# A change to a kernel

A Trainium2 kernel in raw Bass. Each change is traced through the code before it is run; then its result is given, and at the end why.

## The inputs

From the reference program:

~~~python
D_MODEL = 1024
BATCH = 1
SEQ = 256
DEPTH = 2
N_GMLP_GROUPS = 8
GMLP_GROUP_DIM = 64
GMLP_WIDTH = N_GMLP_GROUPS * GMLP_GROUP_DIM
CHUNK = 128
N_SB_HEADS = 8
SB_HEAD_DIM = 64
SB_WIDTH = N_SB_HEADS * SB_HEAD_DIM
SB_BLOCK = 128
EVEN_IN_WIDTH = 2 * GMLP_WIDTH + 3 * SB_WIDTH
EVEN_MIX_WIDTH = GMLP_WIDTH + SB_WIDTH
CONV_WIDTH = D_MODEL
CONV_K = 3
N_GROUPS = 4
EXPERTS_PER_GROUP = 8
N_EXPERTS = N_GROUPS * EXPERTS_PER_GROUP
EXPERT_TOP_K = 2
EXPERT_FF = 512
EPS = 1e-6
N_EVEN = (DEPTH + 1) // 2
N_ODD = DEPTH // 2
kernel_name = "hybrid_gmlp_stickbreak_shortconv_hmoe"
_drawn_inputs = setup_inputs
def setup_inputs(seed: int = 0) -> dict:
    key = jax.random.key(seed)
    ks = jax.random.split(key, 18)
    f32 = jnp.float32
    nrm = lambda k, shape, scale: jax.random.normal(k, shape, f32) * scale
    return {
        "x": jax.random.normal(ks[0], (BATCH, SEQ, D_MODEL), f32),
        "even_w_in": nrm(ks[1], (N_EVEN, D_MODEL, EVEN_IN_WIDTH), D_MODEL ** -0.5),
        "even_w_out": nrm(ks[2], (N_EVEN, EVEN_MIX_WIDTH, D_MODEL), EVEN_MIX_WIDTH ** -0.5),
        "gmlp_w_s": nrm(ks[3], (N_EVEN, N_GMLP_GROUPS, CHUNK, CHUNK), CHUNK ** -0.5),
        "gmlp_b_s": 1.0 + nrm(ks[4], (N_EVEN, N_GMLP_GROUPS, CHUNK), 0.1),
        "gmlp_v_gain": 1.0 + nrm(ks[5], (N_EVEN, N_GMLP_GROUPS, GMLP_GROUP_DIM), 0.05),
        "odd_w_in": nrm(ks[6], (N_ODD, D_MODEL, 3 * CONV_WIDTH), D_MODEL ** -0.5),
        "odd_conv_w": nrm(ks[7], (N_ODD, CONV_K, CONV_WIDTH), CONV_K ** -0.5),
        "odd_w_out": nrm(ks[8], (N_ODD, CONV_WIDTH, D_MODEL), CONV_WIDTH ** -0.5),
        "norm_mix": 1.0 + nrm(ks[9], (DEPTH, D_MODEL), 0.05),
        "norm_ffn": 1.0 + nrm(ks[10], (DEPTH, D_MODEL), 0.05),
        "router_group": nrm(ks[11], (DEPTH, D_MODEL, N_GROUPS), D_MODEL ** -0.5),
        "router_expert": nrm(ks[12], (DEPTH, N_GROUPS, D_MODEL, EXPERTS_PER_GROUP), D_MODEL ** -0.5),
        "w_gate": nrm(ks[13], (DEPTH, N_EXPERTS, D_MODEL, EXPERT_FF), D_MODEL ** -0.5),
        "w_up": nrm(ks[14], (DEPTH, N_EXPERTS, D_MODEL, EXPERT_FF), D_MODEL ** -0.5),
        "w_down": nrm(ks[15], (DEPTH, N_EXPERTS, EXPERT_FF, D_MODEL), EXPERT_FF ** -0.5),
        "norm_final": 1.0 + nrm(ks[16], (D_MODEL,), 0.05),
    }
def setup_inputs(seed=0):
    import zlib
    import numpy as np
    out = dict(_drawn_inputs(seed))
    spreads = {}
    factors = {}
    for name, (base, spread) in spreads.items():
        noise = np.random.default_rng([zlib.crc32(name.encode()), seed]).standard_normal(out[name].shape)
        drawn = base * np.exp(spread * noise) if base else spread * noise
        out[name] = __import__('jax').numpy.asarray(drawn.astype(out[name].dtype))
    for name, factor in factors.items():
        out[name] = (out[name] * factor).astype(out[name].dtype)
    return out
~~~

## The kernel

This version passes the check below. Parts that the changes do not touch are left out, as marked.

~~~python
from contextlib import ExitStack, contextmanager
import concourse.bass as bass
from concourse import mybir
F32 = mybir.dt.float32
F32R = mybir.dt.float32r
I32 = mybir.dt.int32
ALU = mybir.AluOpType
ACT = mybir.ActivationFunctionType
AX_X = mybir.AxisListType.X
P = 128
D = 1024
S = 256
TT = S // P
K = D // P
HK = K // 2
HD = 64
NH = 8
G = 4
EG = 8
NE = G * EG
FF = 512
CAP = 32
NP = P // CAP
FP = FF // NP
DP = D // NP
CONV = 3
EPS = 1e-6
BIG = 1e30
LINEAR = 40.0
RING = 9
LAG = 2
SLOT = 4096
TRI = 3
TRIS = -(-NE // TRI)
TURNS = TRIS - 2
CHUNKS = 2
KC = K // CHUNKS
MAX_MORE = (S - 1) // CAP
MAX_TOTAL = 2 * S // CAP
L_EVEN = 0
EARLY = TURNS * TRI
PER_MOE = 3 * NE - 2
L_MOE = [7, 7 + PER_MOE + 8]
L_ODD = 7 + PER_MOE
L_GAIN = L_MOE[1] + PER_MOE
def trunk(nc, x_in, even_w_in, even_w_out, gmlp_w_s, gmlp_b_s, gmlp_v_gain, odd_w_in, odd_conv_w,
          odd_w_out, norm_mix, norm_ffn, router_group, router_expert, w_gate, w_up, w_down,
          norm_final, out):
    with ExitStack() as ctx:
        def sb(name, cols, dt=F32, rows=P):
            return ctx.enter_context(nc.sbuf_tensor(name, [rows, cols], dt))
        def sem(name):
            return ctx.enter_context(nc.semaphore(name))
        def sb_halves(name, cols, pieces=1):
            with ExitStack() as first:
                halves = [first.enter_context(nc.sbuf_tensor(f"{name}_halves{i}", [P, cols // pieces], F32R))
# ... lines 57 to 59 left out
        x_flat = sb("x", TT * D)
# ... lines 61 to 72 left out
        hT_hi = scr_halves[:, 0:2048].rearrange("p (k t) -> p k t", k=K)
        hT_lo = [w.rearrange("p (k t) -> p k t", k=K) for w in (hn_halves[:, :], scr_halves[:, 2048:4096])]
# ... lines 75 to 84 left out
        PAD = CONV - 1
        ybuf = m[:, 1024:1024 + 4 * (S + PAD)].rearrange("p (j t) -> p j t", j=4)
        cv = m[:, 2056:3080].rearrange("p (j t) -> p j t", j=4)
        used_m = [0]
        def temp(cols):
            at = used_m[0]
            used_m[0] += cols
            assert used_m[0] <= 3080
            return m[:, at:at + cols]
# ... lines 94 to 102 left out
        TAIL = 6
# ... lines 104 to 115 left out
        HALO = NE // 2
        sums = [temp(HALO + NE) for _ in range(2)]
        ident, below, upto, nlin, ones, nones, diag = (sb(n, P) for n in (
            "ident", "below", "upto", "nlin", "ones", "nones", "diag"))
        count = sb("count", S)
        rank32 = sb("rank32", NE)
        eps = sb("eps", 1)
        gains = sb("gains", 4 * K)[:, :].rearrange("p (n k) -> p n k", n=4)
# ... lines 124 to 130 left out
        junk = sb("junk", 16)
        ssq = sb("ssq", TT)
        rstd = sb("rstd", TT)
        ssv = sb("ssv", TT * NH)
        rsv = sb("rsv", TT * NH)
        pos = sb("pos", TT * (NE + 1))
        cw = sb("cw", TT * (NE + 1))
        extra = sb("extra", 2 * NE + 1, I32)
        psum = ctx.enter_context(nc.psum_tensor("psum", [P, 8, 512], F32))
        bank = [psum[:, i, :] for i in range(8)]
        GU, YB, BA, BB = bank[4], bank[5], bank[6], bank[7]
        landed = [sem(f"landed{i}") for i in range(RING)]
        gate_used, out_half = sem("gate_used"), sem("out_half")
        first_landed = [sem(f"first_landed{i}") for i in range(2)]
        early_landed = [sem(f"early_landed{i}") for i in range(2)]
        x_loaded = [sem(f"x_loaded{t}") for t in range(TT)]
        smalls_loaded = [sem(f"smalls_loaded{i}") for i in range(7)]
# ... lines 148 to 153 left out
        x_ready = sem("x_ready")
        std_ready, rstd_ready = sem("std_ready"), sem("rstd_ready")
        hn_dve, hn_act = sem("hn_dve"), sem("hn_act")
        hi_made, lo_made = sem("hi_made"), sem("lo_made")
        w_hi, w_lo = sem("w_hi"), sem("w_lo")
        gate_made, even_hi, even_lo = sem("gate_made"), sem("even_hi"), sem("even_lo")
        mix_made, mix_hi_made, mix_lo_made = sem("mix_made"), sem("mix_hi_made"), sem("mix_lo_made")
        turned, hT_dve, hT_act = sem("turned"), sem("hT_dve"), sem("hT_act")
# ... lines 162 to 172 left out
        o_ready = sem("o_ready")
# ... lines 174 to 186 left out
        def slot(n):
            return ring[:, (n % RING) * SLOT:(n % RING + 1) * SLOT]
        def wide(n):
            return slot(n).rearrange("p (k f) -> p k f", k=K)
        def tall(n):
            return slot(n).rearrange("p (j d) -> p j d", j=4)
        def lo_slot(n):
            return slot_halves[n % RING][:, :]
        def hi_slot(n):
            return lo_slot(n - LAG)
        def used_up(n):
            for l in range(2):
                if L_MOE[l] <= n < L_MOE[l] + PER_MOE:
                    n -= L_MOE[l]
                    if n >= 3 * EARLY:
                        n += 2
                    e, mat = divmod(n, 3)
                    return (gate_used, gu_ready, y_ready)[mat], after(l, e)
            if n < L_MOE[0]:
                return ((q_ready, 2), (k_ready, 2), (vv_ready, 2), (v_ready, 2), (u_ready, 2),
                        (out_half, 1), (o_ready, TT))[n - L_EVEN]
            return ((pc_ready, 2), (ph_ready, 2), (pb_ready, 2), (pc_ready, 4), (ph_ready, 4), (pb_ready, 4),
                    (out_half, 2), (o_ready, 2 * TT + 1))[n - L_ODD]
        def is_split(n):
            return L_EVEN <= n < L_MOE[0] or L_ODD <= n < L_MOE[1]
        def split_number(n):
            return n - L_EVEN if n < L_MOE[0] else L_MOE[0] - L_EVEN + n - L_ODD
        def wait_landed(eng, n, turns=0):
            eng.wait_ge(landed[n % RING], (turns + (n // RING + (n % RING > 0))) * 16)
        @contextmanager
        def further(eng):
            total = eng.value_load(extra[0:1, 2 * NE:2 * NE + 1], min_val=0, max_val=MAX_TOTAL)
            @contextmanager
            def each():
                with eng.Fori(0, NE) as e:
                    blocks = eng.value_load(extra[0:1, bass.ds(e, 1)], min_val=0, max_val=MAX_MORE)
                    before = eng.value_load(extra[0:1, bass.ds(e + NE, 1)], min_val=0, max_val=MAX_TOTAL)
                    with eng.If(blocks > 0):
                        with eng.Fori(0, blocks) as r:
                            yield e, r, before + r + 1
                    eng.nop()
            each.total = total
            with eng.If(total > 0):
                yield each
            eng.nop()
        def after(l, e):
            return e + (NE * l + 1)
        def rest_entry(l, e):
            return L_MOE[l] + 3 * e - 2
        def after_z(l, e):
            return e + ((NE + 1) * l + 2)
# ... lines 238 to 240 left out
        def _(sp):
            def load(n, src, dst):
                sp.dma_start(dst, src).then_inc(landed[n % RING], 16)
            def fill(n, src, dst):
                former = n - RING
                if is_split(former + LAG):
                    former += LAG
                if former >= 0:
                    sp.wait_ge(*used_up(former))
                load(n, src, dst)
            def cols(w, c):
                return w[:, c * 512:(c + 1) * 512].rearrange("(p k) f -> p k f", k=K)
            def outrows(w, r):
                return w[r * 512:(r + 1) * 512, :].rearrange("(j p) d -> p j d", p=P)
            def load_early(l, i):
                w = (w_gate, w_up)[i][l, EARLY].rearrange("(p k) f -> p k f", k=K)
                for half in range(2):
                    sp.dma_start(early[i][half].rearrange("p (k f) -> p k f", k=HK),
                                 w[:, HK * half:HK * (half + 1), :]).then_inc(early_landed[i], 16)
            def expert(l, b, i):
                e = b * TRI + i
# ... lines 262 to 274 left out
            def experts(l):
                for i in range(TRI):
                    expert(l, 0, i)
                if l == 1:
                    sp.wait_ge(o_ready, 2 * TT + 1)
                    load_early(l, 0)
                sp.wait_ge(logits_ready, l + 1)
                load_early(l, 1)
                with sp.Fori(1, TURNS) as b:
                    for i in range(TRI):
                        expert(l, b, i)
                for e in range(EARLY, NE):
                    n = rest_entry(l, e)
                    if e != EARLY:
                        fill(n, w_gate[l, e].rearrange("(p k) f -> p k f", k=K), wide(n))
                        fill(n + 1, w_up[l, e].rearrange("(p k) f -> p k f", k=K), wide(n + 1))
                    fill(n + 2, w_down[l, e].rearrange("(p j) d -> p j d", p=P), tall(n + 2))
                X = xs[l]
                sp.wait_ge(extra_ready, l + 1)
                with further(sp) as each:
                    with each() as (e, r, n):
                        for mat, w in enumerate((w_gate, w_up, w_down)):
                            sp.wait_ge(X[("done", "gate", "gu")[mat]], n)
                            if mat < 2:
                                src = w[l, e].rearrange("(p k) f -> p k f", k=K)
                                dst = xb.rearrange("p (k f) -> p k f", k=K)
                            else:
                                src = w[l, e].rearrange("(p j) d -> p j d", p=P)
                                dst = xb.rearrange("p (j d) -> p j d", j=4)
                            sp.dma_start(dst, src).then_inc(X["landed"], 16)
            def small_loads():
                sp.dma_start(rows[0:24, :], odd_conv_w[0].rearrange("c (j p) -> (c j) p", p=P)).then_inc(smalls_loaded[2], 16)
                sp.dma_start(rows[24:28, :], gmlp_v_gain[0].rearrange("(j a) d -> j (a d)", a=2)).then_inc(smalls_loaded[3], 16)
                for l in range(2):
                    sp.dma_start(rgraw[:, l], router_group[l].rearrange("(p k) g -> p k g", k=K)).then_inc(smalls_loaded[5], 16)
                    sp.dma_start(reraw[:, l], router_expert[l].rearrange("g (p k) e -> p g k e", k=K)).then_inc(smalls_loaded[6], 16)
            for t in range(TT):
                sp.dma_start(x[:, t, :], x_in[0, t * P:(t + 1) * P, :]).then_inc(x_loaded[t], 16)
            sp.dma_start(gains[:, 0:4:2, :], norm_mix.rearrange("n (p k) -> p n k", k=K)).then_inc(smalls_loaded[0], 16)
            sp.dma_start(gains[:, 1:4:2, :], norm_ffn.rearrange("n (p k) -> p n k", k=K)).then_inc(smalls_loaded[1], 16)
            for n, c in enumerate((2, 3, 4, 1, 0)):
                if n == 0:
                    for half in range(2):
                        ks = slice(HK * half, HK * (half + 1))
                        sp.dma_start(wide(L_EVEN)[:, ks, :], cols(even_w_in[0], c)[:, ks, :]).then_inc(first_landed[half], 16)
                    small_loads()
                else:
                    fill(L_EVEN + n, cols(even_w_in[0], c), wide(L_EVEN + n))
            for r in range(2):
                fill(L_EVEN + 5 + r, outrows(even_w_out[0], r), tall(L_EVEN + 5 + r))
            experts(0)
            for n, c in enumerate((2, 4, 0, 3, 5, 1)):
                fill(L_ODD + n, cols(odd_w_in[0], c), wide(L_ODD + n))
            for r in range(2):
                fill(L_ODD + 6 + r, outrows(odd_w_out[0], r), tall(L_ODD + 6 + r))
            experts(1)
# ... lines 331 to 336 left out
        def _(pool):
            steps = [0]
            def link(ins):
                steps[0] += 1
                ins.then_inc(pool_step, 1)
                pool.wait_ge(pool_step, steps[0])
            def ramp(t, base, step, chan, op, fill):
                link(pool.affine_select(out=t[:, :], in_=t[:, :], compare_op=op, fill=fill, base=base,
                                        pattern=[[step, P]], channel_multiplier=chan))
            pool.memset(eps[:, :], EPS)
            pool.memset(ones[:, :], 1.0)
            pool.memset(nones[:, :], -1.0)
            pool.memset(nlin[:, :], -1.0)
            pool.memset(ident[:, :], 0.0)
            pool.memset(below[:, :], 1.0)
            pool.memset(upto[:, :], 1.0)
            pool.memset(diag[:, :], 0.0)
            link(pool.memset(cw[:, :], 0.0))
            ramp(ident, 0, -1, 1, ALU.not_equal, 1.0)
            ramp(below, 0, 1, -1, ALU.is_gt, 0.0)
            ramp(upto, 0, 1, -1, ALU.is_ge, 0.0)
            ramp(diag, 0, 1, -1, ALU.is_gt, -BIG)
            ramp(nlin, 0, -1, 1, ALU.is_ge, 0.0)
            pool.iota(count[:, :], [[1, S]], base=0, channel_multiplier=0, allow_small_or_imprecise_dtypes=True)
            pool.memset(pos[:, :], -1.0)
            link(pool.iota(rank32[:, :], [[-1, NE]], base=NE, channel_multiplier=0,
                           allow_small_or_imprecise_dtypes=True))
            pool.sem_inc(consts_ready, 1)
            for i in (5, 6):
                pool.wait_ge(smalls_loaded[i], 32)
            for l in range(2):
                pool.tensor_copy(rw[:, l, :, 0:G], rgraw[:, l])
                for g in range(G):
                    last = pool.tensor_copy(rw[:, l, :, G + EG * g:G + EG * (g + 1)], reraw[:, l, g])
            last.then_inc(router_ready, 1)
        @block.scalar
        def _(act):
            steps = [0]
            def link(ins):
                steps[0] += 1
                ins.then_inc(act_step, 1)
                act.wait_ge(act_step, steps[0])
            act.wait_ge(consts_ready, 1)
            preloads = [0]
            def preload(func):
                act.activation(junk[:, preloads[0]:preloads[0] + 1], eps[:, 0:1], func)
                preloads[0] += 1
            def weight_hi(n, half):
                c = slice(SLOT // 2 * half, SLOT // 2 * (half + 1))
                if n == L_EVEN:
                    act.wait_ge(first_landed[half], 16)
                else:
                    wait_landed(act, n)
                if n >= LAG:
                    act.wait_ge(*used_up(n - LAG))
                act.activation(hi_slot(n)[:, c], slot(n)[:, c], ACT.Copy).then_inc(w_hi, 1)
            def roots(n):
                preload(ACT.Sqrt)
                for t in range(TT):
                    if n == 0:
                        act.wait_ge(x_loaded[t], 16)
                    else:
                        act.wait_ge(x_ready, TT * (n - 1) + t + 1)
                    link(act.activation(m[:, 0:D], x[:, t, :], ACT.Square, accum_out=ssq[:, t:t + 1]))
                    act.activation(ssq[:, t:t + 1], ssq[:, t:t + 1], ACT.Sqrt, bias=eps[:, 0:1],
                                   scale=1.0 / D).then_inc(std_ready, 1)
            def norm(n):
                if n == 2:
                    weight_hi(L_ODD, 0)
                roots(n)
                if n == 2:
                    weight_hi(L_ODD, 1)
                act.wait_ge(rstd_ready, TT * (n + 1))
                act.activation(hn[:, 1, HK:].rearrange("p k q -> p q k"),
                               x[:, 1, :].rearrange("p (q k) -> p q k", k=K)[:, :, HK:],
                               ACT.Copy, scale=rstd[:, 1:2]).then_inc(hn_act, 1)
                if n == 0:
                    act.wait_ge(smalls_loaded[0], 16)
                    act.wait_ge(smalls_loaded[1], 16)
                    weight_hi(L_EVEN, 0)
                if n % 2 == 0:
                    for j in range(4):
                        act.wait_ge(turned, 4 * n + j + 1)
                        for kk in range(2):
                            k = 2 * j + kk
                            last = act.activation(hT_hi[:, k, :], bank[4 + j][:, kk * S:(kk + 1) * S], ACT.Copy,
                                                  scale=gains[:, n, k:k + 1])
                        last.then_inc(hi_made, 1)
                    if n == 0:
                        weight_hi(L_EVEN, 1)
                    return
                for j in (1, 3):
                    act.wait_ge(turned, 4 * n + j + 1)
                    for kk in range(2):
                        k = 2 * j + kk
                        last = act.activation(hT[:, k, :], bank[4 + j][:, kk * S:(kk + 1) * S], ACT.Copy,
                                              scale=gains[:, n, k:k + 1])
                    last.then_inc(hT_act, 1)
                preload(ACT.Exp)
            def even():
                L = L_EVEN
# ... lines 438 to 491 left out
            def odd():
                L = L_ODD
                def hi(i):
                    for half in range(2):
                        weight_hi(L + i, half)
                def c_copy(s):
                    if s:
                        act.wait_ge(y_made, 2)
                    for j in range(2):
                        act.wait_ge(pc_ready, 2 * s + j + 1)
                        act.activation(cbuf[:, 2 * j:2 * j + 2, :], bank[j][:, :].rearrange("p (j t) -> p j t", j=2),
                                       ACT.Copy).then_inc(pc_taken, 1)
                def mixer_hi(s):
                    for j in range(2):
                        act.wait_ge(mix_made, 2 * s + j + 1)
                        act.activation(mix_hi[1][:, 4 * s + 2 * j:4 * s + 2 * j + 2, :], cv[:, 2 * j:2 * j + 2, :],
                                       ACT.Copy).then_inc(mix_hi_made, 1)
                hi(1)
                c_copy(0)
                hi(2)
                hi(3)
                mixer_hi(0)
                hi(4)
                c_copy(1)
                hi(5)
                hi(6)
                mixer_hi(1)
                hi(7)
# ... lines 520 to 526 left out
            def moe(l):
                act.wait_ge(tops_ready, l + 1)
                for t in range(TT):
                    act.activation(gs[:, t, :], lg[:, t, 0:G], ACT.Exp, bias=gneg[:, t:t + 1], accum_out=gsum[:, t:t + 1])
                    last = act.activation(ex[:, t, :], ml[:, t, 0:NE], ACT.Exp, bias=eneg[:, t:t + 1])
                last.then_inc(exps_ready, 1)
                preload(ACT.Silu)
                with act.Fori(0, TURNS) as b:
                    for i in range(TRI):
                        expert(l, b * TRI + i)
                for e in range(TURNS * TRI, NE):
                    expert(l, e)
                X = xs[l]
                act.wait_ge(extra_ready, l + 1)
                with further(act) as each:
                    with each() as (e, r, n):
                        act.wait_ge(X["gu"], n)
                        act.activation(sg, GU[:, 0:FP], ACT.Silu).then_inc(X["silu"], 1)
                        act.wait_ge(X["turned"], n)
                        act.activation(cmb, BB[:, 0:S], ACT.Copy).then_inc(X["evac"], 1)
                        act.wait_ge(X["y"], n)
                        act.activation(yy, YB[:, 0:DP], ACT.Copy).then_inc(X["yy"], 1)
                    act.wait_ge(X["done"], each.total + 1)
                    preload(ACT.Sqrt)
# ... lines 551 to 566 left out
        def _(dve):
            steps = [0]
            def link(ins):
                steps[0] += 1
                ins.then_inc(dve_step, 1)
                dve.wait_ge(dve_step, steps[0])
            def update(n, t):
                dve.wait_ge(o_ready, (TT + 1) * ((n - 1) // 2) + (t + 1 if n % 2 else TT + 1))
                src = psum[:, 2 * t:2 * t + 2, :] if n % 2 else psum[:, 0:NP, DP * t:DP * (t + 1)]
                xt = x[:, t, :].rearrange("p (c d) -> p c d", c=2 if n % 2 else NP)
                if n % 2:
                    dve.tensor_tensor(xt, src, xt, ALU.add).then_inc(x_ready, 1)
                else:
                    dve.tensor_copy(xt, src).then_inc(x_ready, 1)
            def weight_lo(n, half):
                c = slice(SLOT // 2 * half, SLOT // 2 * (half + 1))
                dve.wait_ge(w_hi, 2 * split_number(n) + half + 1)
                dve.tensor_tensor(lo_slot(n)[:, c], slot(n)[:, c], hi_slot(n)[:, c].bitcast(F32),
                                  ALU.subtract).then_inc(w_lo, 1)
            def norm(n):
                if n == 2:
                    for t in range(TT):
                        update(n, t)
                for t in range(TT):
                    if n % 2:
                        update(n, t)
                    dve.wait_ge(std_ready, TT * n + t + 1)
                    dve.reciprocal(rstd[:, t:t + 1], ssq[:, t:t + 1]).then_inc(rstd_ready, 1)
                    dve.wait_ge(rstd_ready, TT * n + t + 1)
                    ks = slice(0, K) if t == 0 else slice(0, HK)
                    dve.tensor_scalar(hn[:, t, ks].rearrange("p k q -> p q k"),
                                      x[:, t, :].rearrange("p (q k) -> p q k", k=K)[:, :, ks],
                                      rstd[:, t:t + 1], None, ALU.mult).then_inc(hn_dve, 1)
                if n % 2 == 0:
                    weight_lo(L_EVEN if n == 0 else L_ODD, 0)
                if n == 0:
                    dve.wait_ge(smalls_loaded[0], 16)
                    dve.wait_ge(smalls_loaded[1], 16)
                    dve.wait_ge(turned, 4)
                if n % 2 == 0:
                    for j in range(4):
                        dve.wait_ge(hi_made, 2 * n + j + 1)
                        for kk in range(2):
                            k = 2 * j + kk
                            last = dve.scalar_tensor_tensor(out=hT_lo[n // 2][:, k, :], in0=bank[4 + j][:, kk * S:(kk + 1) * S],
                                                            scalar=gains[:, n, k:k + 1], in1=hT_hi[:, k, :].bitcast(F32),
                                                            op0=ALU.mult, op1=ALU.subtract)
                        last.then_inc(lo_made, 1)
                    weight_lo(L_EVEN if n == 0 else L_ODD, 1)
                    return
                for j in (0, 2):
                    dve.wait_ge(turned, 4 * n + j + 1)
                    dve.tensor_tensor(hT[:, 2 * j:2 * j + 2, :], bank[4 + j][:, :].rearrange("p (k t) -> p k t", k=2),
                                      gains[:, n, 2 * j:2 * j + 2].unsqueeze(2).to_broadcast([P, 2, S]),
                                      ALU.mult).then_inc(hT_dve, 1)
            def even():
                L = L_EVEN
# ... lines 624 to 709 left out
            def odd():
                L = L_ODD
# ... lines 712 to 867 left out
            def moe(l):
# ... lines 869 to 882 left out
                X = xs[l]
# ... lines 884 to 903 left out
                    dve.wait_ge(X["done"], each.total + 1)
                    dve.tensor_copy(more[:, 0:1], more[:, 0:1])
            dve.wait_ge(consts_ready, 1)
            for t in range(TT):
                dve.wait_ge(x_loaded[t], 16)
            norm(0)
            even()
            norm(1)
            moe(0)
            norm(2)
            odd()
            norm(3)
            moe(1)
            dve.wait_ge(std_ready, 4 * TT + 1)
            link(dve.reciprocal(rstd[:, :], ssq[:, :]))
            wait_landed(dve, L_GAIN)
            for t in range(TT):
                dve.scalar_tensor_tensor(out=fin[:, t, :].rearrange("p (c d) -> p c d", c=NP),
                                         in0=psum[:, 0:NP, DP * t:DP * (t + 1)], scalar=rstd[:, t:t + 1],
                                         in1=slot(L_GAIN)[:, 0:D].rearrange("p (c d) -> p c d", c=NP),
                                         op0=ALU.mult, op1=ALU.mult).then_inc(final_ready, 1)
        @block.tensor
        def _(pe):
            def norm(n):
                def turn(t):
                    for j in range(4):
                        for kk in range(2):
                            last = pe.transpose(bank[4 + j][:, kk * S + t * P:kk * S + (t + 1) * P],
                                                hn[:, t, 2 * j + kk, :], ident[:, :])
                        if t:
                            last.then_inc(turned, 1)
                pe.wait_ge(hn_dve, TT * n + 1)
                turn(0)
                if n % 2:
                    pe.wait_ge(x_ready, TT * n)
                    for t in range(TT):
                        for part in range(NP):
                            pe.matmul(bank[part][:, DP * t:DP * (t + 1)], ident[:, :], x[:, t, DP * part:DP * (part + 1)],
                                      start=t == 0, stop=False, skip_group_check=True)
                pe.wait_ge(hn_dve, TT * n + 2)
                pe.wait_ge(hn_act, n + 1)
                turn(1)
            def wait_hT(n, k):
                if k % 2 == 0:
                    pe.wait_ge((hT_dve, hT_act)[k // 2 % 2], n - 1 + k // 4 + 1)
            PAIRS = ((0, 0), (0, 1), (1, 0))
            def halves(n, **dims):
                form = "p (k f) -> p k f" if "k" in dims else "p (j d) -> p j d"
                return [w.rearrange(form, **dims) for w in (hi_slot(n), lo_slot(n))]
            def channels(n, banks, ready):
                l = int(n >= L_ODD)
                first = n in (L_EVEN, L_ODD)
                w, h = halves(n, k=K), (hT_hi, hT_lo[l])
                if not first:
                    pe.wait_ge(w_lo, 2 * split_number(n) + 2)
                for ks in ((range(HK), range(HK, K)) if first else (range(K),)):
                    if first:
                        pe.wait_ge(w_lo, 2 * split_number(n) + ks[0] // HK + 1)
                    for c in range(4):
                        for k in ks:
                            if first and c == 0 and k % 2 == 0:
                                pe.wait_ge(lo_made, 4 * l + k // 2 + 1)
                            for a, b in PAIRS:
                                last = pe.matmul(bank[banks[c // 2]][:, (c % 2) * S:(c % 2 + 1) * S],
                                                 w[a][:, k, P * c:P * (c + 1)], h[b][:, k, :],
                                                 start=k == 0 and a + b == 0 and not (first and c % 2),
                                                 stop=k == K - 1 and a == 1, skip_group_check=first)
                        if c % 2 and k == K - 1:
                            last.then_inc(ready, 1)
            def tokens(n, banks, ready):
                w, h = halves(n, k=K), (hT_hi, hT_lo[0])
                pe.wait_ge(w_lo, 2 * split_number(n) + 2)
                for t in range(TT):
                    for k in range(K):
                        for a, b in PAIRS:
                            last = pe.matmul(bank[banks[t]][:, :], h[a][:, k, P * t:P * (t + 1)], w[b][:, k, :],
                                             start=k == 0 and a + b == 0, stop=k == K - 1 and a == 1)
                    last.then_inc(ready, 1)
            def project_out(n, l, wait_rows):
                mix = (mix_hi[l], mix_lo[l])
                for r in range(2):
                    w = halves(n + r, j=4)
                    pe.wait_ge(w_lo, 2 * split_number(n + r) + 2)
                    order = [(j, t) for j in range(4) for t in range(TT)] if r == 0 else \
                        [(j, t) for t in range(TT) for j in range(4)]
                    for j, t in order:
# ... lines 990 to 1001 left out
            def even():
                L = L_EVEN
# ... lines 1004 to 1071 left out
            def odd():
                L = L_ODD
                for s in range(2):
                    if s:
                        pe.wait_ge(pc_taken, 2)
                    channels(L + 3 * s, (0, 1), pc_ready)
                    if s:
                        pe.wait_ge(y_made, 2)
                    channels(L + 3 * s + 1, (2, 3), ph_ready)
                    if s:
                        pe.wait_ge(mix_made, 2)
                    channels(L + 3 * s + 2, (4, 5), pb_ready)
                pe.wait_ge(y_made, 4)
                project_out(L + 6, 1, lambda j: pe.wait_ge(mix_lo_made, j // 2 + 1))
# ... lines 1086 to 1147 left out
            def moe(l):
# ... lines 1149 to 1173 left out
                X = xs[l]
# ... lines 1175 to 1206 left out
NAMES = ("x", "even_w_in", "even_w_out", "gmlp_w_s", "gmlp_b_s", "gmlp_v_gain", "odd_w_in", "odd_conv_w",
         "odd_w_out", "norm_mix", "norm_ffn", "router_group", "router_expert", "w_gate", "w_up", "w_down",
         "norm_final")
def kernel(**inputs):
# ... lines 1211 to 1215 left out
    for name in NAMES:
        a = np.ascontiguousarray(inputs[name])
        arrays[f"in_{name}"] = a
        args.append(nc.dram_tensor(f"in_{name}", a.shape, mybir.dt.from_np(a.dtype), kind="ExternalInput").ap())
    args.append(nc.dram_tensor("out", (1, S, D), F32, kind="ExternalOutput").ap())
# ... lines 1221 to 1223 left out
~~~

## The check

Each version is built for the chip and then run in the instruction-level simulator with its race detector on. The run must end, and the outputs must be finite and agree with the reference within bounds. A version can fail by a data race, a semaphore race, a deadlock, NaN or inf, wrong values, a read of memory that it has not written, or a refusal by the build. The simulator fills memory that was never written with NaN and refuses most reads of bytes that still belong to an earlier tile. The race detector takes semaphore waits and drains, with what follows from them, as order. Queue order serves between TensorE's matmuls and transposes, except in the row-tile case below; on another engine it does not order a compute instruction's write after an earlier compute instruction's read, whatever the distance. It also counts as data races, when nothing orders them, two engines on one PSUM bank and 32-partition quadrant, reads included; two matmuls from different row tiles of one tiling mode into one bank and quadrant; and two Pool instructions in which different Q7 cores both read or both write the same 16 partitions, the cores being counted from each operand's start partition. A wait on an engine's compute instruction covers its earlier compute instructions. Most reads of SBUF or PSUM bytes last written under another tensor's name are refused, padding included.

## Change 1, to the kernel above

~~~diff
--- before.py
+++ after.py
@@ -34,6 +34,7 @@
 TRIS = -(-NE // TRI)
 TURNS = TRIS - 2
 CHUNKS = 2
+QUARTERS = 4
 KC = K // CHUNKS
 MAX_MORE = (S - 1) // CAP
 MAX_TOTAL = 2 * S // CAP
@@ -43,6 +44,7 @@
 L_MOE = [7, 7 + PER_MOE + 8]
 L_ODD = 7 + PER_MOE
 L_GAIN = L_MOE[1] + PER_MOE
+APART = [L_EVEN, L_ODD]
 def trunk(nc, x_in, even_w_in, even_w_out, gmlp_w_s, gmlp_b_s, gmlp_v_gain, odd_w_in, odd_conv_w,
           odd_w_out, norm_mix, norm_ffn, router_group, router_expert, w_gate, w_up, w_down,
           norm_final, out):
@@ -85,6 +87,7 @@
         PAD = CONV - 1
         ybuf = m[:, 1024:1024 + 4 * (S + PAD)].rearrange("p (j t) -> p j t", j=4)
         cv = m[:, 2056:3080].rearrange("p (j t) -> p j t", j=4)
+        rdiag = m[:, 2560:2560 + TT * P].rearrange("p (t c) -> p t c", t=TT)
         used_m = [0]
         def temp(cols):
             at = used_m[0]
@@ -131,6 +134,7 @@
         junk = sb("junk", 16)
         ssq = sb("ssq", TT)
         rstd = sb("rstd", TT)
+        part_ssq = sb("part_ssq", 2 * TT)
         ssv = sb("ssv", TT * NH)
         rsv = sb("rsv", TT * NH)
         pos = sb("pos", TT * (NE + 1))
@@ -141,7 +145,7 @@
         GU, YB, BA, BB = bank[4], bank[5], bank[6], bank[7]
         landed = [sem(f"landed{i}") for i in range(RING)]
         gate_used, out_half = sem("gate_used"), sem("out_half")
-        first_landed = [sem(f"first_landed{i}") for i in range(2)]
+        first_landed = [sem(f"first_landed{i}") for i in range(QUARTERS)]
         early_landed = [sem(f"early_landed{i}") for i in range(2)]
         x_loaded = [sem(f"x_loaded{t}") for t in range(TT)]
         smalls_loaded = [sem(f"smalls_loaded{i}") for i in range(7)]
@@ -154,6 +158,8 @@
         x_ready = sem("x_ready")
         std_ready, rstd_ready = sem("std_ready"), sem("rstd_ready")
         hn_dve, hn_act = sem("hn_dve"), sem("hn_act")
+        norm_sums, norm_half, norm_ssq = sem("norm_sums"), sem("norm_half"), sem("norm_ssq")
+        norm_root, norm_inv, norm_diag = sem("norm_root"), sem("norm_inv"), sem("norm_diag")
         hi_made, lo_made = sem("hi_made"), sem("lo_made")
         w_hi, w_lo = sem("w_hi"), sem("w_lo")
         gate_made, even_hi, even_lo = sem("gate_made"), sem("even_hi"), sem("even_lo")
@@ -211,8 +217,15 @@
             return L_EVEN <= n < L_MOE[0] or L_ODD <= n < L_MOE[1]
         def split_number(n):
             return n - L_EVEN if n < L_MOE[0] else L_MOE[0] - L_EVEN + n - L_ODD
+        def is_first(n):
+            return n in (L_EVEN, L_ODD)
+        def split_count(n, part):
+            return 2 * split_number(n) + 2 * (n > L_EVEN) + 2 * (n > L_ODD) + part + 1
+        def split_whole(n):
+            return split_count(n, QUARTERS - 1 if is_first(n) else 1)
         def wait_landed(eng, n, turns=0):
-            eng.wait_ge(landed[n % RING], (turns + (n // RING + (n % RING > 0))) * 16)
+            apart = sum(n > z and n % RING == z % RING for z in APART)
+            eng.wait_ge(landed[n % RING], (turns + (n // RING + 1 - apart)) * 16)
         @contextmanager
         def further(eng):
             total = eng.value_load(extra[0:1, 2 * NE:2 * NE + 1], min_val=0, max_val=MAX_TOTAL)
@@ -250,6 +263,10 @@
                 load(n, src, dst)
             def cols(w, c):
                 return w[:, c * 512:(c + 1) * 512].rearrange("(p k) f -> p k f", k=K)
+            def load_quarters(n, src):
+                for q in range(QUARTERS):
+                    ks = slice(2 * q, 2 * q + 2)
+                    sp.dma_start(wide(n)[:, ks, :], src[:, ks, :]).then_inc(first_landed[q], 16)
             def outrows(w, r):
                 return w[r * 512:(r + 1) * 512, :].rearrange("(j p) d -> p j d", p=P)
             def load_early(l, i):
@@ -314,9 +331,7 @@
             sp.dma_start(gains[:, 1:4:2, :], norm_ffn.rearrange("n (p k) -> p n k", k=K)).then_inc(smalls_loaded[1], 16)
             for n, c in enumerate((2, 3, 4, 1, 0)):
                 if n == 0:
-                    for half in range(2):
-                        ks = slice(HK * half, HK * (half + 1))
-                        sp.dma_start(wide(L_EVEN)[:, ks, :], cols(even_w_in[0], c)[:, ks, :]).then_inc(first_landed[half], 16)
+                    load_quarters(L_EVEN, cols(even_w_in[0], c))
                     small_loads()
                 else:
                     fill(L_EVEN + n, cols(even_w_in[0], c), wide(L_EVEN + n))
@@ -324,7 +339,11 @@
                 fill(L_EVEN + 5 + r, outrows(even_w_out[0], r), tall(L_EVEN + 5 + r))
             experts(0)
             for n, c in enumerate((2, 4, 0, 3, 5, 1)):
-                fill(L_ODD + n, cols(odd_w_in[0], c), wide(L_ODD + n))
+                if n == 0:
+                    sp.wait_ge(*used_up(L_ODD - RING))
+                    load_quarters(L_ODD, cols(odd_w_in[0], c))
+                else:
+                    fill(L_ODD + n, cols(odd_w_in[0], c), wide(L_ODD + n))
             for r in range(2):
                 fill(L_ODD + 6 + r, outrows(odd_w_out[0], r), tall(L_ODD + 6 + r))
             experts(1)
@@ -381,50 +400,61 @@
             def preload(func):
                 act.activation(junk[:, preloads[0]:preloads[0] + 1], eps[:, 0:1], func)
                 preloads[0] += 1
-            def weight_hi(n, half):
-                c = slice(SLOT // 2 * half, SLOT // 2 * (half + 1))
-                if n == L_EVEN:
-                    act.wait_ge(first_landed[half], 16)
+            def weight_hi(n, part):
+                parts = QUARTERS if is_first(n) else 2
+                c = slice(SLOT // parts * part, SLOT // parts * (part + 1))
+                if is_first(n):
+                    act.wait_ge(first_landed[part], 16 * (1 + (n == L_ODD)))
                 else:
                     wait_landed(act, n)
                 if n >= LAG:
                     act.wait_ge(*used_up(n - LAG))
                 act.activation(hi_slot(n)[:, c], slot(n)[:, c], ACT.Copy).then_inc(w_hi, 1)
+            def norm_even(n):
+                preload(ACT.Sqrt)
+                if n == 0:
+                    act.wait_ge(x_loaded[0], 16)
+                    act.activation(m[:, 0:D], x[:, 0, :], ACT.Square, accum_out=ssq[:, 0:1]).then_inc(norm_sums, 1)
+                    act.wait_ge(norm_sums, 1)
+                else:
+                    act.wait_ge(o_ready, TT + 1)
+                    for h in range(2):
+                        if h:
+                            act.wait_ge(norm_half, 1)
+                        for t in range(TT):
+                            last = act.activation(m[:, 512 * (2 * h + t):512 * (2 * h + t + 1)].rearrange("p (c d) -> p c d", c=2),
+                                                  psum[:, 2 * h:2 * h + 2, DP * t:DP * (t + 1)], ACT.Square,
+                                                  accum_out=part_ssq[:, 2 * h + t:2 * h + t + 1])
+                        last.then_inc(norm_sums, 1)
+                act.wait_ge(norm_ssq, n // 2 + 1)
+                act.activation(ssq[:, :], ssq[:, :], ACT.Sqrt, bias=eps[:, 0:1], scale=1.0 / D).then_inc(norm_root, 1)
+                if n == 0:
+                    act.wait_ge(smalls_loaded[0], 16)
+                    act.wait_ge(smalls_loaded[1], 16)
+                for j in range(4):
+                    weight_hi(L_ODD if n else L_EVEN, j)
+                    act.wait_ge(turned, 4 * n + j + 1)
+                    for kk in range(2):
+                        k = 2 * j + kk
+                        last = act.activation(hT_hi[:, k, :], bank[4 + j][:, kk * S:(kk + 1) * S], ACT.Copy,
+                                              scale=gains[:, n, k:k + 1])
+                    last.then_inc(hi_made, 1)
             def roots(n):
                 preload(ACT.Sqrt)
                 for t in range(TT):
-                    if n == 0:
-                        act.wait_ge(x_loaded[t], 16)
-                    else:
-                        act.wait_ge(x_ready, TT * (n - 1) + t + 1)
+                    act.wait_ge(x_ready, TT * (n - 1) + t + 1)
                     link(act.activation(m[:, 0:D], x[:, t, :], ACT.Square, accum_out=ssq[:, t:t + 1]))
                     act.activation(ssq[:, t:t + 1], ssq[:, t:t + 1], ACT.Sqrt, bias=eps[:, 0:1],
                                    scale=1.0 / D).then_inc(std_ready, 1)
             def norm(n):
-                if n == 2:
-                    weight_hi(L_ODD, 0)
+                if n % 2 == 0:
+                    norm_even(n)
+                    return
                 roots(n)
-                if n == 2:
-                    weight_hi(L_ODD, 1)
-                act.wait_ge(rstd_ready, TT * (n + 1))
+                act.wait_ge(rstd_ready, TT * (n // 2 + 1))
                 act.activation(hn[:, 1, HK:].rearrange("p k q -> p q k"),
                                x[:, 1, :].rearrange("p (q k) -> p q k", k=K)[:, :, HK:],
                                ACT.Copy, scale=rstd[:, 1:2]).then_inc(hn_act, 1)
-                if n == 0:
-                    act.wait_ge(smalls_loaded[0], 16)
-                    act.wait_ge(smalls_loaded[1], 16)
-                    weight_hi(L_EVEN, 0)
-                if n % 2 == 0:
-                    for j in range(4):
-                        act.wait_ge(turned, 4 * n + j + 1)
-                        for kk in range(2):
-                            k = 2 * j + kk
-                            last = act.activation(hT_hi[:, k, :], bank[4 + j][:, kk * S:(kk + 1) * S], ACT.Copy,
-                                                  scale=gains[:, n, k:k + 1])
-                        last.then_inc(hi_made, 1)
-                    if n == 0:
-                        weight_hi(L_EVEN, 1)
-                    return
                 for j in (1, 3):
                     act.wait_ge(turned, 4 * n + j + 1)
                     for kk in range(2):
@@ -571,49 +601,63 @@
                 ins.then_inc(dve_step, 1)
                 dve.wait_ge(dve_step, steps[0])
             def update(n, t):
-                dve.wait_ge(o_ready, (TT + 1) * ((n - 1) // 2) + (t + 1 if n % 2 else TT + 1))
-                src = psum[:, 2 * t:2 * t + 2, :] if n % 2 else psum[:, 0:NP, DP * t:DP * (t + 1)]
-                xt = x[:, t, :].rearrange("p (c d) -> p c d", c=2 if n % 2 else NP)
-                if n % 2:
-                    dve.tensor_tensor(xt, src, xt, ALU.add).then_inc(x_ready, 1)
-                else:
-                    dve.tensor_copy(xt, src).then_inc(x_ready, 1)
-            def weight_lo(n, half):
-                c = slice(SLOT // 2 * half, SLOT // 2 * (half + 1))
-                dve.wait_ge(w_hi, 2 * split_number(n) + half + 1)
+                dve.wait_ge(o_ready, (TT + 1) * (n // 2) + t + 1)
+                xt = x[:, t, :].rearrange("p (c d) -> p c d", c=2)
+                dve.tensor_tensor(xt, psum[:, 2 * t:2 * t + 2, :], xt, ALU.add).then_inc(x_ready, 1)
+            def weight_lo(n, part):
+                parts = QUARTERS if is_first(n) else 2
+                c = slice(SLOT // parts * part, SLOT // parts * (part + 1))
+                dve.wait_ge(w_hi, split_count(n, part))
                 dve.tensor_tensor(lo_slot(n)[:, c], slot(n)[:, c], hi_slot(n)[:, c].bitcast(F32),
                                   ALU.subtract).then_inc(w_lo, 1)
+            def norm_even(n):
+                if n == 0:
+                    dve.wait_ge(x_loaded[1], 16)
+                    link(dve.scalar_tensor_tensor(out=m[:, D:2 * D], in0=x[:, 1, :], scalar=1.0, in1=x[:, 1, :],
+                                                  op0=ALU.mult, op1=ALU.mult, accum_out=ssq[:, 1:2]))
+                    dve.wait_ge(norm_sums, 1)
+                    dve.sem_inc(norm_ssq, 1)
+                else:
+                    dve.wait_ge(o_ready, TT + 1)
+                    for h in (1, 0):
+                        if h == 0:
+                            dve.wait_ge(norm_sums, 2)
+                        dve.tensor_copy(x_flat[:, :].rearrange("p (t c d) -> p c t d", t=TT, c=NP)[:, 2 * h:2 * h + 2],
+                                        psum[:, 2 * h:2 * h + 2, :].rearrange("p c (t d) -> p c t d", t=TT)).then_inc(x_ready, 1)
+                        dve.sem_inc(norm_half, 1)
+                    dve.wait_ge(norm_sums, 3)
+                    dve.tensor_tensor(ssq[:, :], part_ssq[:, 0:TT], part_ssq[:, TT:2 * TT], ALU.add).then_inc(norm_ssq, 1)
+                dve.wait_ge(norm_root, n // 2 + 1)
+                dve.reciprocal(rstd[:, :], ssq[:, :]).then_inc(norm_inv, 1)
+                dve.wait_ge(norm_inv, n // 2 + 1)
+                for t in range(TT):
+                    dve.tensor_scalar(rdiag[:, t, :], ident[:, :], rstd[:, t:t + 1], None, ALU.mult).then_inc(norm_diag, 1)
+                if n == 0:
+                    dve.wait_ge(smalls_loaded[0], 16)
+                    dve.wait_ge(smalls_loaded[1], 16)
+                    dve.wait_ge(turned, 4)
+                for j in range(4):
+                    weight_lo(L_ODD if n else L_EVEN, j)
+                    dve.wait_ge(hi_made, 2 * n + j + 1)
+                    for kk in range(2):
+                        k = 2 * j + kk
+                        last = dve.scalar_tensor_tensor(out=hT_lo[n // 2][:, k, :], in0=bank[4 + j][:, kk * S:(kk + 1) * S],
+                                                        scalar=gains[:, n, k:k + 1], in1=hT_hi[:, k, :].bitcast(F32),
+                                                        op0=ALU.mult, op1=ALU.subtract)
+                    last.then_inc(lo_made, 1)
             def norm(n):
-                if n == 2:
-                    for t in range(TT):
-                        update(n, t)
-                for t in range(TT):
-                    if n % 2:
-                        update(n, t)
-                    dve.wait_ge(std_ready, TT * n + t + 1)
+                if n % 2 == 0:
+                    norm_even(n)
+                    return
+                for t in range(TT):
+                    update(n, t)
+                    dve.wait_ge(std_ready, TT * (n // 2) + t + 1)
                     dve.reciprocal(rstd[:, t:t + 1], ssq[:, t:t + 1]).then_inc(rstd_ready, 1)
-                    dve.wait_ge(rstd_ready, TT * n + t + 1)
+                    dve.wait_ge(rstd_ready, TT * (n // 2) + t + 1)
                     ks = slice(0, K) if t == 0 else slice(0, HK)
                     dve.tensor_scalar(hn[:, t, ks].rearrange("p k q -> p q k"),
                                       x[:, t, :].rearrange("p (q k) -> p q k", k=K)[:, :, ks],
                                       rstd[:, t:t + 1], None, ALU.mult).then_inc(hn_dve, 1)
-                if n % 2 == 0:
-                    weight_lo(L_EVEN if n == 0 else L_ODD, 0)
-                if n == 0:
-                    dve.wait_ge(smalls_loaded[0], 16)
-                    dve.wait_ge(smalls_loaded[1], 16)
-                    dve.wait_ge(turned, 4)
-                if n % 2 == 0:
-                    for j in range(4):
-                        dve.wait_ge(hi_made, 2 * n + j + 1)
-                        for kk in range(2):
-                            k = 2 * j + kk
-                            last = dve.scalar_tensor_tensor(out=hT_lo[n // 2][:, k, :], in0=bank[4 + j][:, kk * S:(kk + 1) * S],
-                                                            scalar=gains[:, n, k:k + 1], in1=hT_hi[:, k, :].bitcast(F32),
-                                                            op0=ALU.mult, op1=ALU.subtract)
-                        last.then_inc(lo_made, 1)
-                    weight_lo(L_EVEN if n == 0 else L_ODD, 1)
-                    return
                 for j in (0, 2):
                     dve.wait_ge(turned, 4 * n + j + 1)
                     dve.tensor_tensor(hT[:, 2 * j:2 * j + 2, :], bank[4 + j][:, :].rearrange("p (k t) -> p k t", k=2),
@@ -904,8 +948,6 @@
                     dve.wait_ge(X["done"], each.total + 1)
                     dve.tensor_copy(more[:, 0:1], more[:, 0:1])
             dve.wait_ge(consts_ready, 1)
-            for t in range(TT):
-                dve.wait_ge(x_loaded[t], 16)
             norm(0)
             even()
             norm(1)
@@ -914,7 +956,7 @@
             odd()
             norm(3)
             moe(1)
-            dve.wait_ge(std_ready, 4 * TT + 1)
+            dve.wait_ge(std_ready, 2 * TT + 1)
             link(dve.reciprocal(rstd[:, :], ssq[:, :]))
             wait_landed(dve, L_GAIN)
             for t in range(TT):
@@ -925,6 +967,19 @@
         @block.tensor
         def _(pe):
             def norm(n):
+                if n % 2 == 0:
+                    if n == 0:
+                        for t in range(TT):
+                            pe.wait_ge(x_loaded[t], 16)
+                    pe.wait_ge(norm_diag, TT * (n // 2 + 1))
+                    for j in range(4):
+                        for kk in range(2):
+                            for t in range(TT):
+                                xk = x[:, t, :].rearrange("p (q k) -> p k q", k=K)[:, 2 * j + kk, :]
+                                last = pe.matmul(bank[4 + j][:, kk * S + t * P:kk * S + (t + 1) * P], xk, rdiag[:, t, :],
+                                                 start=True, stop=True)
+                        last.then_inc(turned, 1)
+                    return
                 def turn(t):
                     for j in range(4):
                         for kk in range(2):
@@ -932,16 +987,15 @@
                                                 hn[:, t, 2 * j + kk, :], ident[:, :])
                         if t:
                             last.then_inc(turned, 1)
-                pe.wait_ge(hn_dve, TT * n + 1)
+                pe.wait_ge(hn_dve, TT * (n // 2) + 1)
                 turn(0)
-                if n % 2:
-                    pe.wait_ge(x_ready, TT * n)
-                    for t in range(TT):
-                        for part in range(NP):
-                            pe.matmul(bank[part][:, DP * t:DP * (t + 1)], ident[:, :], x[:, t, DP * part:DP * (part + 1)],
-                                      start=t == 0, stop=False, skip_group_check=True)
-                pe.wait_ge(hn_dve, TT * n + 2)
-                pe.wait_ge(hn_act, n + 1)
+                pe.wait_ge(x_ready, TT * n)
+                for t in range(TT):
+                    for part in range(NP):
+                        pe.matmul(bank[part][:, DP * t:DP * (t + 1)], ident[:, :], x[:, t, DP * part:DP * (part + 1)],
+                                  start=t == 0, stop=False, skip_group_check=True)
+                pe.wait_ge(hn_dve, TT * (n // 2) + 2)
+                pe.wait_ge(hn_act, n // 2 + 1)
                 turn(1)
             def wait_hT(n, k):
                 if k % 2 == 0:
@@ -952,17 +1006,16 @@
                 return [w.rearrange(form, **dims) for w in (hi_slot(n), lo_slot(n))]
             def channels(n, banks, ready):
                 l = int(n >= L_ODD)
-                first = n in (L_EVEN, L_ODD)
+                first = is_first(n)
                 w, h = halves(n, k=K), (hT_hi, hT_lo[l])
                 if not first:
-                    pe.wait_ge(w_lo, 2 * split_number(n) + 2)
-                for ks in ((range(HK), range(HK, K)) if first else (range(K),)):
+                    pe.wait_ge(w_lo, split_whole(n))
+                for ks in ([range(2 * q, 2 * q + 2) for q in range(QUARTERS)] if first else (range(K),)):
                     if first:
-                        pe.wait_ge(w_lo, 2 * split_number(n) + ks[0] // HK + 1)
+                        pe.wait_ge(w_lo, split_count(n, ks[0] // 2))
+                        pe.wait_ge(lo_made, 4 * l + ks[0] // 2 + 1)
                     for c in range(4):
                         for k in ks:
-                            if first and c == 0 and k % 2 == 0:
-                                pe.wait_ge(lo_made, 4 * l + k // 2 + 1)
                             for a, b in PAIRS:
                                 last = pe.matmul(bank[banks[c // 2]][:, (c % 2) * S:(c % 2 + 1) * S],
                                                  w[a][:, k, P * c:P * (c + 1)], h[b][:, k, :],
@@ -972,7 +1025,7 @@
                             last.then_inc(ready, 1)
             def tokens(n, banks, ready):
                 w, h = halves(n, k=K), (hT_hi, hT_lo[0])
-                pe.wait_ge(w_lo, 2 * split_number(n) + 2)
+                pe.wait_ge(w_lo, split_whole(n))
                 for t in range(TT):
                     for k in range(K):
                         for a, b in PAIRS:
@@ -983,7 +1036,7 @@
                 mix = (mix_hi[l], mix_lo[l])
                 for r in range(2):
                     w = halves(n + r, j=4)
-                    pe.wait_ge(w_lo, 2 * split_number(n + r) + 2)
+                    pe.wait_ge(w_lo, split_whole(n + r))
                     order = [(j, t) for j in range(4) for t in range(TT)] if r == 0 else \
                         [(j, t) for t in range(TT) for j in range(4)]
                     for j, t in order:
~~~

### Trace

1. The hunks in order.
 - New names: `QUARTERS = 4`, `APART = [0, 101]`, `rdiag` as `m[:, 2560:2816]`, `part_ssq` (4 columns), six semaphores `norm_*`, and four `first_landed` instead of two.
 - Count helpers: `split_count` and `split_whole` for `w_hi`/`w_lo`; `wait_landed` gets a new formula.
 - SP: `load_quarters` for loads 0 and 101.
 - ACT: `weight_hi` by quarters; new `norm_even`; `roots` and `norm` kept for odd n only.
 - DVE: `update` for odd n only, `weight_lo` by quarters, new `norm_even`; the `x_loaded` waits before `norm(0)` go; the final `std_ready` count changes.
 - PE: `norm` for even n becomes matmuls of x against `rdiag` into banks 4 to 7; `channels`, `tokens` and `project_out` get new counts.

2. Landing counts. L_MOE = [7, 109], L_ODD = 101, L_GAIN = 203. Load 101 goes to slot 2 without touching `landed[2]`. Loads 2, 11, …, 92 are eleven increments, and load 110 is the twelfth. The formula gives 110 // 9 + 1 - 1 = 12. For n = 9 it gives 1 + 1 - 1 = 1, as before. For n = 203 (slot 5) it gives 23, unchanged. Does a `turns` argument break this? It only adds one round per turn, and bases above 101 already subtract. The counts agree.

3. The load of 101. The old `fill(101)` had former 92, and `is_split(94)` is false, so it waited on `used_up(92)`. The new `sp.wait_ge(*used_up(L_ODD - RING))` is the same wait. `first_landed[q]` receives 16 from load 0 and 32 in total after load 101. Could the second increment meet the wait for 16? SP issues it after `gate_used` for expert 29 of layer 0, which PE reaches only after using the even weights that ACT split after that wait. Closed by that chain.

4. Split counts. n = 0 gives 1 to 4; n = 1 gives 2 + 2 + part + 1 = 5, 6; n = 6 gives 15, 16; n = 101 has split number 7 and gives 14 + 2 + part + 1 = 17 to 20; n = 102 gives 21, 22. These are the running numbers of increments. Hidden callers of `weight_hi` and `weight_lo` pass parts 0 and 1 for ordinary loads, as `hi(i)` does.

5. Counts of the odd norms. `std_ready` is 1, 2 in norm(1), 3, 4 in norm(3), then 5 = `2 * TT + 1`. `hn_dve` is waited at 1, 2, then 3, 4; `hn_act` at 1, 2. `x_ready` gets 2 in norm(1), 2 in `norm_even(2)` and 2 in norm(3); `roots(3)` waits for 5, 6 and PE for 6. All agree.

6. `norm_even(0)`. ACT squares x tile 0 into `m[:, 0:1024]` with `norm_sums` 1. DVE squares tile 1 into `m[:, 1024:2048]`, linked, so `ssq[:, 1:2]` has been written before `dve.sem_inc(norm_ssq, 1)`. ACT waits for `norm_sums` 1 and `norm_ssq` 1 before the root. DVE then waits `norm_root`, `norm_inv`, and writes both halves of `rdiag`; PE waits `norm_diag` 2 and both `x_loaded`. Is the removed DVE wait on `x_loaded[0]` needed? DVE first touches tile 0 in `update(1, 0)`, after an `o_ready` from PE, which itself waited for both tiles. Closed. Whether early data share these parts of `m` lies in lines left out.

7. PE in `norm_even`. `xk` takes channels q*8 + k, so the matmul gives x transposed times rstd, laid out as the old `hn` transposes were. Each 128-column output has `start=True, stop=True`; the zero region clears bits only, and no column is accumulated later, so clearing is harmless. `turned` is 1 to 4 for n = 0 and 9 to 12 for n = 2; `hi_made` is 1 to 4 and 5 to 8. DVE reads bank 4 + j only after ACT's `hi_made`. At n = 0 it waits `turned` 4, and PE touches a bank only before its `turned`.

8. `norm_even(2)`, first trip. Both engines wait `o_ready` 3. ACT's h = 0 reads `psum[:, 0:2, ...]`, banks 0 and 1, in two instructions, the last raising `norm_sums` to 2. DVE's loop is `for h in (1, 0)`, so its first `tensor_copy` reads `psum[:, 2:4, :]`, banks 2 and 3. These are disjoint.

9. Second trip. ACT's h = 1 runs `act.wait_ge(norm_half, 1)` and then reads banks 2 and 3 with `ACT.Square`. What raises `norm_half`? The DVE copy carries `.then_inc(x_ready, 1)`. The increment of `norm_half` is the separate line `dve.sem_inc(norm_half, 1)` behind it, with no wait on `x_ready`, no link and no drain between. The Trainium skill on PSUM says that a standalone sequencer increment behind an engine instruction is not a completion signal: the sequencer waits for dispatch only, and the increment belongs on the producing instruction or on a drain.

10. Is `sem_inc` safe as used elsewhere? Pool's `pool.sem_inc(consts_ready, 1)` follows a `link`, which waits for `pool_step`. DVE's `sem_inc(norm_ssq, 1)` at n = 0 also follows a `link`. Both have a completion wait before them; this one does not. So nothing orders the copy of banks 2 and 3 (2 x 512 elements on each partition) before ACT's reads of the same banks in all four quadrants. Does another wait on ACT cover it? Between `o_ready` and the h = 1 reads ACT meets only `norm_half`; it does not wait for `x_ready` in this path.

11. The other direction. DVE's h = 0 copy waits `norm_sums` 2, carried by ACT's second read of banks 0 and 1, and that wait covers the first. So this half is ordered. The fault is on banks 2 and 3 only. Two engines reading one bank and quadrant without order count as a data race under the check, and the skill lists ScalarE read against VectorE read as a collision.

12. Remaining places. `rdiag` at n = 2 is written after DVE waits `norm_root`, which follows ACT's wait on `norm_ssq`; earlier DVE, ACT and PE uses of those columns are covered. ACT's squares write `m[:, 0:2048]` after `o_ready` only, where the old code also waited on DVE's `x_ready`; whether late DVE uses in `moe` overlap lies in lines left out. `part_ssq` is written in four columns before `norm_sums` 3 lets DVE add them. No cyclic wait appears: DVE's h = 1 copy waits for ACT nowhere, and ACT's h = 0 waits for DVE nowhere.

13. Weighing. Counts, landing waits, shapes and accumulation flags close. What stays open is step 9: an increment that can fire while the copy is still reading PSUM banks 2 and 3, followed by ACT reads of those banks. If `sem_inc` were treated as a drain, this would close, but the printed uses, each with a link ahead, point the other way. The forecast is a data race on a PSUM bank in `norm_even(2)`.

Verdict before the run: it fails with a data race (chance of passing: 21 in 100).

### Result

The version failed with a data race.

~~~text
PsumBankConflict: PSUM bank conflict (core 0): Activation READ(psum) and the earlier DVE READ(psum) both use PSUM bank 2, partitions 0-31, and nothing orders them: the earlier instruction is DVE instruction #355 and engine Activation is only synchronized with DVE instructions through #354.
Prior Instruction I-1642 : DVE TensorCopy wait:S[o_ready]>=3 out=[dt.float32@x_set+512:[[2048, 128], [256, 2], [1024, 2], [1, 256]]] in=[dt.float32@psum_set+1024:[[4096, 128], [1, 1024]]]  update:S[x_ready]++1
Current Instruction I-816 : ACT Activation wait:S[norm_half]>=1 out=[dt.float32@m_set+1024:[[5128, 128], [1, 512]], dt.float32@part_ssq_set+2:[[4, 128], [1, 1]]] in=[dt.float32@psum_set+1024:[[4096, 128], [512, 2], [1, 256]], 0, 1, 0] func=ActivationFunctionType.Square 
~~~

## Trying a fix

Step 9 found it. DVE #355 is the h = 1 copy of banks 2 and 3, and only `x_ready` marks its completion; the increment of `norm_half` reaches Activation with #354 alone. Waiting for `x_ready` 3 supplies completion, so `norm_half` can go.

~~~diff
--- before.py
+++ after.py
@@ -159,5 +159,5 @@
         std_ready, rstd_ready = sem("std_ready"), sem("rstd_ready")
         hn_dve, hn_act = sem("hn_dve"), sem("hn_act")
-        norm_sums, norm_half, norm_ssq = sem("norm_sums"), sem("norm_half"), sem("norm_ssq")
+        norm_sums, norm_ssq = sem("norm_sums"), sem("norm_ssq")
         norm_root, norm_inv, norm_diag = sem("norm_root"), sem("norm_inv"), sem("norm_diag")
         hi_made, lo_made = sem("hi_made"), sem("lo_made")
@@ -421,5 +421,5 @@
                     for h in range(2):
                         if h:
-                            act.wait_ge(norm_half, 1)
+                            act.wait_ge(x_ready, TT + 1)
                         for t in range(TT):
                             last = act.activation(m[:, 512 * (2 * h + t):512 * (2 * h + t + 1)].rearrange("p (c d) -> p c d", c=2),
@@ -625,5 +625,4 @@
                         dve.tensor_copy(x_flat[:, :].rearrange("p (t c d) -> p c t d", t=TT, c=NP)[:, 2 * h:2 * h + 2],
                                         psum[:, 2 * h:2 * h + 2, :].rearrange("p c (t d) -> p c t d", t=TT)).then_inc(x_ready, 1)
-                        dve.sem_inc(norm_half, 1)
                     dve.wait_ge(norm_sums, 3)
                     dve.tensor_tensor(ssq[:, :], part_ssq[:, 0:TT], part_ssq[:, TT:2 * TT], ALU.add).then_inc(norm_ssq, 1)
~~~

norm(1) leaves `x_ready` at 2, so 3 is the completed copy of banks 2 and 3. The copy of banks 0 and 1 makes 4, on the same engine and behind `norm_sums` 2, so it cannot stand in for 3. No cycle arises: the first copy needs only `o_ready`. The later counts of 5 and 6 stay. The remaining risk is a fault after this point in layer 1, such as reuse of `m` in left-out lines, which the first run never reached. Chance of passing: 83 in 100.

The patched version passed the check.

The run confirms the count of 3 and shows no second fault in what the check covers; the patched version was not run on a chip. The patch cures the fault: ACT's reads of banks 2 and 3 now follow the completed copy. It adds no order beyond that, and ACT's h = 1 reads may still overlap DVE's copy of banks 0 and 1. Putting `norm_half` on the copy itself was not tried.

## Why change 1 failed

The deciding rule is the one that step 9 cites: a sequencer increment behind an engine instruction, with no completion wait or drain between, proves its dispatch, not its completion. In the starting kernel ACT squared `x`, after the `x_ready` that DVE's `update` carried, and read no PSUM bank there. A run on a chip could go wrong too (not run): the skill measured overlapping ScalarE and VectorE reads of one bank and quadrant as a hardware error with mostly wrong data.

The trace in hindsight. Step 9 decided it, and step 11 rightly limits the fault to banks 2 and 3. The counts of steps 2, 4 and 5 recount correctly. Step 12's "earlier DVE, ACT and PE uses of those columns are covered" rests on left-out lines. Its clause that ACT writes `m[:, 0:2048]` "after `o_ready` only" is too wide: it holds for the h = 0 squares, `m[:, 0:1024]`, while the h = 1 squares write `m[:, 1024:2048]` after `norm_half` as well, which by the message orders them after DVE through #354. In the patched version they follow `x_ready` 3 instead. For `m[:, 0:1024]` the patch changes no wait; the lines that decide its order are left out, and the check of the patched version reported no race. Step 13's doubt whether `sem_inc` acts as a drain is settled by the message: the checker does not treat it so.

To carry over. When one engine hands a PSUM bank or other memory to another through a semaphore, check that the increment rides on the instruction that last touches it or on a later engine instruction of the same engine, or follows a completion wait or a drain; a bare `sem_inc` behind it proves only dispatch.
